# A change to a kernel

A Trainium2 kernel in raw Bass. Each change is traced through the code before it is run; then its result is given, and at the end why.

## The inputs

From the reference program:

~~~python
D_MODEL = 1024
BATCH = 1
SEQ = 512
DEPTH = 1
CTX_LEN = 256
GRID_W = 64
EPS = 1e-6
CHUNK = 128
A_GROUPS = 8
A_WIDTH = 1024
A_GROUP_DIM = A_WIDTH // A_GROUPS
N_HEADS = 16
N_KV_HEADS = 4
HEAD_DIM = 64
B_WIDTH = N_HEADS * HEAD_DIM
KV_WIDTH = N_KV_HEADS * HEAD_DIM
WINDOW = 128
BLOCK = 128
ROPE_BASE = 10000.0
N_EXPERTS = 16
CAPACITY_FACTOR = 2
D_EXPERT = 2048
OFF_U = 0
OFF_VA = OFF_U + A_WIDTH
OFF_Q = OFF_VA + A_WIDTH
OFF_K = OFF_Q + B_WIDTH
OFF_VB = OFF_K + KV_WIDTH
OFF_GATE = OFF_VB + KV_WIDTH
IN_COLS = OFF_GATE + 2 * D_MODEL
N_META = 16
N_DIR = 2
RWKV_HEADS = 8
RWKV_WIDTH = RWKV_HEADS * HEAD_DIM
DECAY_LORA = 64
ICL_LORA = 64
GATE_LORA = 160
LNX_EPS = 64e-5
ATTN_Q_HEADS = 8
ATTN_KV_HEADS = 2
ATTN_GROUP = ATTN_Q_HEADS // ATTN_KV_HEADS
ATTN_Q_WIDTH = ATTN_Q_HEADS * HEAD_DIM
ATTN_KV_WIDTH = ATTN_KV_HEADS * HEAD_DIM
Q_BLOCK = 128
ROPE_THETA = 10000.0
AXIS_DIM = HEAD_DIM // 2
AXIS_FREQS = AXIS_DIM // 2
D_FF = 4 * D_MODEL
NORM_EPS = 1e-6
def setup_inputs(seed=0):
    out = dict(first_inputs(seed))
    for name, value in second_inputs(seed + 1).items():
        if name != "x":
            out[name + "_2"] = value
    for name, value in third_inputs(seed + 2).items():
        if name != "x":
            out[name + "_3"] = value
    return out
def setup_inputs(seed=0):
    import zlib
    import numpy as np
    out = dict(_drawn_inputs(seed))
    spreads = {}
    factors = {'norm1_g': 2.829,
     'b_merge_gate': 8.0,
     'gmlp_ln_g': 4.497,
     'gmlp_ln_b': 8.0,
     'b_spatial': 8.0,
     'attn_sink': 64.0,
     'norm2_g': 3.139,
     'k_norm_g_2': 2.892,
     'pre_norm_3': 8.0,
     'post_norm_3': 8.0,
     'even_conv_b_3': 64.0,
     'ret_gn_3': 200.0,
     'q_a_norm_3': 8.0,
     'kv_a_norm_3': 8.0}
    for name, (base, spread) in spreads.items():
        noise = np.random.default_rng([zlib.crc32(name.encode()), seed]).standard_normal(out[name].shape)
        drawn = base * np.exp(spread * noise) if base else spread * noise
        out[name] = __import__('jax').numpy.asarray(drawn.astype(out[name].dtype))
    for name, factor in factors.items():
        out[name] = (out[name] * factor).astype(out[name].dtype)
    return out
~~~

## The kernel

This version passes the check below. Parts that the changes do not touch are left out, as marked.

~~~python
from contextlib import ExitStack, contextmanager
import numpy as np
import concourse.bass as bass
from concourse import mybir
ALU = mybir.AluOpType
ACT = mybir.ActivationFunctionType
AX = mybir.AxisListType
F32 = mybir.dt.float32
I32 = mybir.dt.int32
P = 128
D = 1024
KC = D // P
# ... lines 13 to 23 left out
NBLK = 9
# ... lines 25 to 54 left out
    before = np.where(a[None] >= a[:, None], 0, neg)
    after = np.where(a[None] <= a[:, None], 0, neg)
# ... lines 57 to 60 left out
    before = [p < f, p > f]
# ... lines 62 to 83 left out
def columns(parts):
    at, where = 0, {}
    for name, a in parts:
        where[name] = (at, at + a.shape[1])
        at += a.shape[1]
    return where, at
# ... lines 90 to 97 left out
        self.sem, self.base, self.sent = sem, 0, 0
    def add(self, by):
        self.sent += by
        return by
# ... lines 102 to 108 left out
        self.engine, self.count = engine, count
# ... lines 110 to 128 left out
        self.psum = ctx.enter_context(nc.psum_tensor("banks", [P, BANKS * 512], F32))
        self.bank = [self.psum[:, 512 * i:512 * i + 512] for i in range(BANKS)]
# ... lines 131 to 145 left out
        self.side = [{k: count(f"side{i}_{k}") for k in ("squared", "summed", "kept", "rooted", "inverse", "spread", "chunk", "shifted", "step")}
                     for i in range(6)]
# ... lines 148 to 165 left out
        self.tiles, self.named, self.issued, self.done = [], {}, 0, 0
# ... lines 167 to 175 left out
        at = self.pcols[name] + i
        return self.param[rows, at:at + 1]
    def use_params(self, which, at=0):
        first = at
# ... lines 180 to 209 left out
        self.slot, self.turn, self.before, last, turns = [], [], [], {}, [0] * slots
# ... lines 211 to 245 left out
class DenseStage:
    def __init__(self, core, jobs, banks=range(BANKS), before=(), lanes=(), loads=(), pool_too=False):
        self.pool_too, self.later = pool_too, 0
        self.core, self.banks, self.before, self.lanes, self.loads = core, list(banks), before, lanes, loads
        self.ready = {}
        self.emptied = {"act": core.read_act, "dve": core.read_dve}
        self.work, self.units, self.first = [], [], {}
        count, full, nb = {"act": 0, "dve": 0}, 0, len(self.banks)
        for name, groups_for in jobs:
            self.first[name] = len(self.units)
            for c0, cw, group in core.named[name]:
                todo = list(groups_for(c0, cw))
                gs = []
                for i, (m, nn, operands, by, evict, *post) in enumerate(todo):
# ... lines 260 to 262 left out
                    unit = dict(m=m, nn=nn, operands=operands, by=by, evict=evict, post=post[0] if post else None, nth=count[by],
                                used=group[-1][0] + 1 if last else None, full=full, bank=core.bank[self.banks[at % nb]],
                                old=self.units[at - nb] if at >= nb else None)
# ... lines 266 to 272 left out
    def after(self, name, i, other, j, by=1):
        self.ready[self.first[name] + i] = [lambda pe, k: self.wait_evicted(pe, other, j + by * k)]
    def wait_evicted(self, engine, name, i):
        unit = self.units[self.first[name] + i]
        sem = self.emptied[unit["by"]]
        engine.wait_ge(sem.sem, sem.at(unit["nth"]))
    def tensor(self, pe):
        core = self.core
        at = 0
        for group, gs in self.work:
            kcs = sum(kc for _, _, kc, _ in group)
            for n, kk0, kc, cw in group:
                core.weight_ready(pe, n)
                w = core.ring_tile(n)
                for i, u in enumerate(gs):
                    out = u["bank"][0:u["m"], 0:u["nn"]]
                    if kk0 == 0 and u["old"]:
                        freed = self.emptied[u["old"]["by"]]
                        pe.wait_ge(freed.sem, freed.at(u["old"]["nth"]))
# ... lines 292 to 305 left out
        core = self.core
# ... lines 307 to 334 left out
        core = self.core
# ... lines 336 to 388 left out
def units_of(x, tokens, read, by="act", post=None, first=0):
# ... lines 390 to 402 left out
class Norm(Side):
    def __init__(self, core, sems, x, kc, tokens, squares, out, gain, n, eps=1e-6, shift=None, square=None, post=None, banks=(0, 2, 6),
                 keep=None, root_at=32):
        self.parted = False
        self.core, self.s, self.x, self.kc, self.tokens, self.squares, self.out = core, core.side[sems], x, kc, tokens, squares, out
        self.gain, self.n, self.eps, self.shift, self.square, self.post = gain, n, eps, shift, square, post
        self.wide = min(4, kc) if kc != 3 else 2
        bank = lambda i: core.psum[:, 512 * i:]
        self.part, self.sums, self.spread = bank(banks[0])[:, 0:tokens], bank(banks[1]), bank(banks[2])[:, 0:tokens]
# ... lines 412 to 414 left out
        sem = self.s["shifted" if self.shift else "chunk"]
# ... lines 416 to 426 left out
        core, s, mm, tokens = self.core, self.s, self.core.nc.tensor.matmul, self.tokens
# ... lines 428 to 444 left out
        core, s, mm, tokens = self.core, self.s, self.core.nc.tensor.matmul, self.tokens
# ... lines 446 to 453 left out
        core, s, nc, tokens = self.core, self.s, self.core.nc, self.tokens
# ... lines 455 to 464 left out
        ins = root(core, self.root[:, 0:full], self.sums[:, 0:full], self.n, self.eps)
# ... lines 466 to 480 left out
        core, s, nc, tokens = self.core, self.s, self.core.nc, self.tokens
# ... lines 482 to 489 left out
        ins = nc.vector.reciprocal(self.root[:, 0:full], self.root[:, 0:full])
# ... lines 491 to 544 left out
class TwoNorms(Side):
    def __init__(self, core, sems, x, squares, gain_squared, gain, out, keeps, root, meta=None):
        self.core, self.s, self.x, self.squares, self.gain_squared, self.gain, self.out = core, core.side[sems], x, squares, gain_squared, gain, out
        self.keeps, self.meta = keeps, meta
        self.part, self.sums, self.second = core.bank[0:2], core.bank[2], core.bank[3]
        self.first, self.both, self.spread_meta = core.bank[5], core.bank[7], core.bank[6][:, SEQ - META:SEQ]
# ... lines 551 to 554 left out
        core, s, mm = self.core, self.s, self.core.nc.tensor.matmul
# ... lines 556 to 581 left out
        core, s, nc = self.core, self.s, self.core.nc
# ... lines 583 to 628 left out
class NormAgain(Side):
    def __init__(self, core, sems, x, root, gain, out):
        self.core, self.s, self.x, self.gain, self.out = core, core.side[sems], x, gain, out
# ... lines 632 to 636 left out
        core, s, mm, ident = self.core, self.s, self.core.nc.tensor.matmul, self.core.c("common", "ident")
# ... lines 638 to 649 left out
class HeadNorm(Side):
    def __init__(self, core, sems, x, chunks, tokens, squares, keep, sel, pick, per, n, eps, gain, out, banks, root, first=None,
                 after=None, scale=None, floor=None):
        self.after, self.scale, self.floor = after, scale, floor
        self.core, self.s, self.x, self.chunks, self.tokens, self.squares, self.keep = core, core.side[sems], x, chunks, tokens, squares, keep
        self.sel, self.pick, self.per, self.n, self.eps, self.gain, self.out, self.root = sel, pick, per, n, eps, gain, out, root
        self.groups = [range(c, min(c + 4, chunks)) for c in range(0, chunks, 4)]
        bank = lambda i: core.psum[:, 512 * i:]
        self.part, self.sums, self.spread = bank(banks[0])[:, 0:tokens], bank(banks[1]), [bank(b)[:, 0:tokens] for b in banks[2:]]
        self.first = first
        tiles = token_tiles(tokens)
        self.col = lambda t, c: (t * chunks + c) * per
    def pe(self, pe):
        core, s, mm, tokens, per = self.core, self.s, self.core.nc.tensor.matmul, self.tokens, self.per
        for i, cs in enumerate(self.groups):
# ... lines 665 to 696 left out
        core, s, nc, tokens = self.core, self.s, self.core.nc, self.tokens
        for i, cs in enumerate(self.groups):
# ... lines 699 to 711 left out
        ins = root(core, self.root[:, 0:self.col(full, 0)], self.sums[:, 0:self.col(full, 0)], self.n, self.eps)
# ... lines 713 to 719 left out
        core, s, nc, tokens = self.core, self.s, self.core.nc, self.tokens
# ... lines 721 to 733 left out
        for at in roots:
# ... lines 735 to 745 left out
class Centre(Side):
    def __init__(self, core, sems, x, chunks, tokens, sel, n, banks):
        self.core, self.s, self.x, self.chunks, self.tokens, self.sel, self.n = core, core.side[sems], x, chunks, tokens, sel, n
        self.sums = [core.psum[:, 512 * b:512 * b + tokens] for b in banks]
    def pe(self, pe):
        core, s = self.core, self.s
# ... lines 752 to 769 left out
class Rope(Side):
    def __init__(self, core, sems, x, chunks, tokens, rot, cos, sin, banks, tmp, first=None):
        self.core, self.s, self.x, self.chunks, self.tokens = core, core.side[sems], x, chunks, tokens
        self.rot, self.cos, self.sin, self.first, self.running = rot, cos, sin, first, {}
# ... lines 774 to 776 left out
        core, s = self.core, self.s
# ... lines 778 to 790 left out
        core, s, nc = self.core, self.s, self.core.nc
# ... lines 792 to 810 left out
        self.side, self.n = side, n
# ... lines 812 to 817 left out
class Exchange(Side):
    def __init__(self, core, sems, x, out, chunks, tokens, banks, first):
        self.core, self.s, self.x, self.out, self.chunks, self.tokens, self.first = core, core.side[sems], x, out, chunks, tokens, first
        self.swapped = [core.psum[:, 512 * b:512 * b + tokens] for b in banks]
    def pe(self, pe):
        core, s = self.core, self.s
        for c in range(self.chunks):
            self.first(pe, c)
            if c >= len(self.swapped):
                pe.wait_ge(s["chunk"].sem, s["chunk"].at(c - len(self.swapped) + 1))
# ... lines 828 to 835 left out
    def dve(self, dve):
        s = self.s
        for c in range(self.chunks):
            dve.wait_ge(s["spread"].sem, s["spread"].at(c + 1))
            self.core.nc.vector.tensor_copy(self.out[:, c, 0:self.tokens],
                                            self.swapped[c % len(self.swapped)]).then_inc(s["chunk"].sem, s["chunk"].add(1))
            yield
def token_groups(x, tokens, c, cw, read, by, c0=0):
# ... lines 844 to 847 left out
def copy_to(core, dst):
    def read(eng, ps, ch, t0, t1):
        to = dst[0:ps.shape[0], ch, t0:t1]
        if eng == "act":
            return core.nc.scalar.copy(to, ps)
        return core.nc.vector.tensor_copy(to, ps)
    return read
def root(core, out, sums, n, eps):
    return core.nc.scalar.activation(out, sums, ACT.Sqrt, scale=1.0 / n, bias=core.eps[eps][0:out.shape[0]])
# ... lines 857 to 866 left out
        self.tensor, self.at = tensor, at
# ... lines 868 to 870 left out
def attention(core, pairs, scale, rows, probs, dv, base=0, gate=None, rest=None):
    nc, ident = core.nc, core.c("common", "ident")
    n, width = len(pairs), rows[0].shape[1] // 2
    row = [[r[:, h * width:(h + 1) * width] for h in range(2)] for r in rows]
# ... lines 875 to 877 left out
        core.att[k] for k in ("s_ready", "s_read", "m_ready", "e_ready", "n_ready", "t_ready", "t_read", "o_ready", "o_read"))
# ... lines 879 to 882 left out
    with core.stage() as block:
        @block.tensor
        def _(pe):
# ... lines 886 to 927 left out
            def values(i):
# ... lines 929 to 933 left out
                def product(h, b):
                    v, kp = heads[h][4][b]
                    at = 512 * h + b * P if b < 4 else TAIL + P * h
                    to = out[64 * h:64 * h + 64, 0:m] if one_pass else out[:, P * h:P * h + m]
                    return nc.tensor.matmul(to, v, (probs if b < 4 else rest)[i % 2][0:kp, at:at + m], start=b == 0, stop=b == len(heads[h][4]) - 1)
# ... lines 939 to 1039 left out
        self.core, self.rows, self.bank, self.at, self.evicted, self.slots = core, rows, bank, at, evicted, slots
    def pe(self, pe):
        core, mm = self.core, self.core.nc.tensor.matmul
# ... lines 1043 to 1059 left out
        self.core, self.va, self.u, self.ws, self.bsB, self.mixed, self.consts, self.sums, self.square = core, va, u, ws, bsB, mixed, consts, sums, square
        self.banks, self.u_ready, self.va_ready = [core.bank[b] for b in banks], u_ready, va_ready
        self.mean, self.var = core.small[:, 24:28], core.small[:, 28:32]
    def pe(self, pe):
        core, m, mm = self.core, self.core.mix, self.core.nc.tensor.matmul
# ... lines 1065 to 1083 left out
        core, m, nc = self.core, self.core.mix, self.core.nc
# ... lines 1085 to 1104 left out
        core, m, nc = self.core, self.core.mix, self.core.nc
# ... lines 1106 to 1147 left out
        self.core, self.silu, self.kept, self.i = core, silu, kept, i
# ... lines 1149 to 1151 left out
        self.bank = banks[len(uses) % len(banks)]
# ... lines 1153 to 1156 left out
        core = self.core
# ... lines 1158 to 1168 left out
        core = self.core
# ... lines 1170 to 1183 left out
        tt, step = self.products.core.nc.vector.tensor_tensor, Chain(dve, self.count)
# ... lines 1185 to 1198 left out
def first_block(core):
    nc, dram = core.nc, core.dram
    X, H, S2, S3, S4, S5, S6 = [s[:, :].rearrange("p (k t) -> p k t", k=KC) for s in core.slab]
    x, h = X[:, :, META:], H[:, :, 0:SEQ]
    flat = [s[:, :] for s in core.slab]
# ... lines 1204 to 1226 left out
    core.weight_limit = core.expert_tile + SLOTS - 1
# ... lines 1228 to 1237 left out
            sp.dma_start(core.area[:, 0:width], dram["first"]).then_inc(at_tables.sem, 16)
# ... lines 1239 to 1408 left out
    both = lambda t, p: t[:, 2 * p:2 * p + 2, :]
# ... lines 1410 to 1455 left out
class RouterInputs(Side):
    def __init__(self, core, wr, gain, shift, gained, row, bank):
        self.core, self.s, self.wr, self.gain, self.shift, self.gained, self.row, self.bank = core, core.side[0], wr, gain, shift, gained, row, bank
    def pe(self, pe):
        pe.wait_ge(self.core.loaded.sem, self.core.loaded.at(16))
        for k in range(KC):
            last = self.core.nc.tensor.matmul(self.bank, self.shift[:, k:k + 1].broadcast_to([P, P]), self.wr[:, k, :], start=k == 0, stop=k == KC - 1)
        last.then_inc(self.s["summed"].sem, self.s["summed"].add(1))
        yield
    def dve(self, dve):
# ... lines 1466 to 1469 left out
        nc.vector.tensor_tensor(self.gained[:, :, 0:EXPERTS], self.wr, self.gain.unsqueeze(2).broadcast_to([P, KC, EXPERTS]), ALU.mult)
# ... lines 1471 to 1473 left out
class Router(Side):
    def __init__(self, core, x, squares, gained, row, outputs):
        self.core, self.x, self.squares, self.gained, self.row, self.outputs, self.s = core, x, squares, gained, row, outputs, core.side[1]
# ... lines 1477 to 1552 left out
    def dve(self, dve):
        core, nc, s = self.core, self.core.nc, self.s
        aff, r, tmax, left, by_expert = self.aff, self.r, self.tmax, self.left, self.by_expert
        by_token = lambda t: t.unsqueeze(2).broadcast_to([P, 4, EXPERTS])
# ... lines 1557 to 1561 left out
        step(nc.vector.tensor_tensor(aff, aff, self.row.unsqueeze(1).broadcast_to([P, 4, EXPERTS]), ALU.add))
        step(nc.vector.tensor_reduce(tmax[:, 0:4], aff, AX.X, ALU.max))
        nc.vector.tensor_tensor(aff, aff, by_token(tmax[:, 0:4]), ALU.subtract).then_inc(core.v2a.sem, core.v2a.add(1))
        dve.wait_ge(core.a2v.sem, core.a2v.at(1))
        step(nc.vector.tensor_reduce(tmax[:, 4:8], aff, AX.X, ALU.add))
# ... lines 1567 to 1579 left out
def experts(core, x, xtok, rank, aff, iota, gain, shift):
# ... lines 1581 to 1598 left out
    ahead_of = [(core.slab[0].rearrange("p (k t) -> p k t", k=KC)[:, :, 0:META], core.dram["meta"]),
                (core.use_params("p2", columns([(n, np.zeros((1, w))) for n, w in PARAMS["p1"]])[1]), core.dram["p2"]),
                (core.area[:, 0:columns(masks)[1]], core.dram["second"])]
# ... lines 1602 to 1605 left out
    with core.stage() as block:
# ... lines 1607 to 1740 left out
        def _(dve):
            def pick(i):
                mine = slice(2 * i, 2 * i + 2)
                by_expert = lambda t: t.rearrange("p t (e s) -> p t e s", e=2)
                all4 = lambda t: t[:, :, mine].unsqueeze(3).broadcast_to([P, 4, 2, CAP])
# ... lines 1746 to 1748 left out
                slots = iota.unsqueeze(1).unsqueeze(1).broadcast_to([P, 4, 2, CAP])
# ... lines 1750 to 1770 left out
            def add(i):
                for ch in range(KC):
                    dve.wait_ge(moe["comb_full"].sem, moe["comb_full"].at(KC * i + ch + 1))
                    if i >= 1:
                        dve.wait_ge(moe["added"].sem, moe["added"].at(KC * (i - 1) + ch + 1))
                    nc.vector.scalar_tensor_tensor(out=x[:, ch, :], in0=CB[ch % 2][:, :], scalar=core.mod[:, 40 + ch, 0:1], in1=x[:, ch, :],
                                                   op0=ALU.mult, op1=ALU.add).then_inc(moe["added"].sem, moe["added"].add(1))
# ... lines 1778 to 1842 left out
class Gates(Side):
    def __init__(self, core, sems, z, weights, g, tokens, shifted):
        self.core, self.s, self.z, self.weights, self.g, self.tokens, self.shifted = core, core.side[sems], z, weights, g, tokens, shifted
        self.units = [(c, a, b) for c in range(4) for a, b in splits_of(tokens)]
    def pe(self, pe):
# ... lines 1848 to 1850 left out
        for i, (c, a, b) in enumerate(self.units):
# ... lines 1852 to 1857 left out
    def act(self, act):
# ... lines 1859 to 1864 left out
        for i, (c, a, b) in enumerate(self.units):
# ... lines 1866 to 1868 left out
    def dve(self, dve):
        for _ in range(len(self.units) + 1):
            yield
def second_block(core):
    nc, dram = core.nc, core.dram
    X, H, S2, S3, S4, S5, S6 = [s.rearrange("p (k t) -> p k t", k=KC) for s in core.slab]
# ... lines 1875 to 1896 left out
    norms = TwoNorms(core, 0, X[:, :, META:], S6[:, :, 0:SEQ], gains[:, 0:8], gains[:, 8:16], H[:, :, META:],
                     [core.rstd[:, 0:SEQ], core.slab[4][:, 0:SEQ]], small[:, 32:48],
                     (X[:, :, 0:META], H[:, :, 0:META], meta_gain, core.work[:, 2 * RW:2 * RW + KC * META].rearrange("p (k t) -> p k t", k=KC)))
# ... lines 1900 to 1928 left out
    goes_on = core.area[:, columns(second_constants())[1]:][:, 0:WIDE]
# ... lines 1930 to 1979 left out
    again = NormAgain(core, 0, X, small[:, 32:48], lambda k: core.col("mix_g", k), H)
# ... lines 1981 to 1995 left out
    def outputs_first(side, last, n):
        pe_steps = side.pe
# ... lines 1998 to 2000 left out
        side.pe = steps
# ... lines 2002 to 2043 left out
    added = lambda dve, p: nc.vector.tensor_tensor(pair_of(X, 2 * p), raw[p % 2], pair_of(X, 2 * p), ALU.add)
    SevenStage(core, [SevenProducts(core, "wo2", lambda k, a, b: ga[:, 4 * k:4 * k + 4, a:b], T, core.slab[5], Carve(core.slab[6]), lambda p: raw[p % 2],
                                    added, "dve", behind=lambda act, p: nc.scalar.activation(pair_of(S3, 2 * p), pair_of(X, 2 * p), ACT.Square))]).run()
# ... lines 2047 to 2056 left out
    loads = [(p3, dram["p3"]), (core.area[:, 0:columns(consts)[1]], dram["third"]), (where.bitcast(I32), dram["positions"].partition_broadcast(P))]
    normed = Norm(core, 0, X, KC, T, S3, H, lambda c: core.col("ffn_g", c), D)
    flat = Carve(spare[:, :, :].rearrange("p k c -> p (k c)"))
    normed_h = core.side[0]["chunk"]
# ... lines 2061 to 2063 left out
    down = DeepProducts(core, "ff2", hidden, T, X, S6, H, ring4, core.rstd[:, 0:T // 2], Carve(core.work), up)
    SevenStage(core, [up, down], before=[normed], loads=loads, lanes=[(10, [Angles(core, 1, where, core.work[:, SEQ:2 * SEQ], len(loads))])]).run()
class SevenStage(DenseStage):
    def __init__(self, core, parts, before=(), lanes=(), loads=(), banks=range(BANKS), pool_too=False):
        self.core, self.parts, self.before, self.lanes, self.loads, self.pool_too = core, parts, before, lanes, loads, pool_too
        self.units = range(sum(4 * part.count for part in parts)) if pool_too else ()
# ... lines 2070 to 2080 left out
class SevenProducts:
# ... lines 2082 to 2123 left out
    def follow(self, done, uses, banks):
# ... lines 2125 to 2135 left out
        totals.update(product=7 * new - finals, sums=0 if self.sums_of else 1, plain=4 * self.plain, plain_read=4 * self.plain, rows=self.count if self.post else 0,
# ... lines 2137 to 2144 left out
    def product_done(self, engine, p, which):
# ... lines 2146 to 2148 left out
        else:
            before = sum(7 - pair[2] for pair in self.pairs[self.plain:p])
            self.after(engine, "product", before + self.ORDER.index(which) + 1)
# ... lines 2152 to 2163 left out
    def product(self, bank, a, b):
        mm, h = self.core.nc.tensor.matmul, self.h
        if self.rows:
            for t in range(2):
                for k in range(h):
                    last = mm(bank[:, t, :], b[:, k, t * P:(t + 1) * P], a[:, k, :], start=k == 0, stop=k == h - 1)
            return last
        for k in range(h):
            last = mm(bank, a[:, k, :], b[:, k, :], start=k == 0, stop=k == h - 1)
        return last
    def pe(self, pe, before):
# ... lines 2175 to 2196 left out
        for p in range(self.plain, self.count):
# ... lines 2198 to 2203 left out
            for at, which in enumerate(self.ORDER):
# ... lines 2205 to 2209 left out
                last = self.product(self.bank[p, which], a, b)
                if which == 3 and final:
                    last.then_inc(core.weight_used.sem, 1)
                else:
                    self.done(last, "product")
# ... lines 2215 to 2341 left out
class DeepProducts:
# ... lines 2343 to 2365 left out
    def product_done(self, engine, i, which):
        if which == 3:
            engine.wait_ge(self.core.weight_used.sem, self.tiles[i][2] + 1)
        else:
            s = self.core.deep["product"]
# ... lines 2371 to 2375 left out
    def pe(self, pe, before):
# ... lines 2377 to 2379 left out
        for i, (q, t, tile, A) in enumerate(self.tiles):
# ... lines 2381 to 2384 left out
            for at, which in enumerate(self.order(i)):
# ... lines 2386 to 2388 left out
                if q and t == 0:
                    after("read", 7 * (q - 1) + self.order(1).index(which) + 1)
# ... lines 2391 to 2400 left out
                else:
                    last.then_inc(s["product"].sem, s["product"].add(1))
                yield
    def act(self, act):
# ... lines 2405 to 2409 left out
        for q in range(4):
            act.wait_ge(s["read"].sem, s["read"].at(7 * q + 7))
            nc.scalar.activation(self.squares[:, 2 * q:2 * q + 2, :], self.out[:, 2 * q:2 * q + 2, :], ACT.Square)
    def dve(self, dve):
# ... lines 2414 to 2442 left out
        for i, (q, t, tile, A) in enumerate(self.tiles):
            X = lambda a, b: self.out[:, 2 * q + a, self.halves[b][0]:self.halves[b][1]]
# ... lines 2445 to 2447 left out
            for at, which in enumerate(self.order(i)):
# ... lines 2449 to 2461 left out
                if t:
                    if which == 4:
                        done(add(X(1, 0), P_(4)), "read")
                    if which == 1:
                        done(nc.vector.tensor_copy(s1, P_(1)), "read")
                        dve.wait_ge(s["read"].sem, s["read"].at(7 * q + 2))
                        add(X(0, 0), s1)
                    if which == 6:
                        done(tt(u2, P_(6), s1, ALU.add), "read")
                        dve.wait_ge(s["read"].sem, s["read"].at(7 * q + 3))
                        add(X(0, 1), u2)
                    if which == 7:
                        done(tt(u3, P_(7), u2, ALU.add), "read")
                        dve.wait_ge(s["read"].sem, s["read"].at(7 * q + 4))
                        add(X(1, 0), u3)
                        add(X(1, 1), u3)
                    if which == 2:
                        done(add(X(0, 0), P_(2)), "read")
                    if which == 5:
                        step(add(X(0, 1), P_(5)))
                        done(add(X(1, 1), P_(5)), "read")
                    if which == 3:
                        done(add(X(0, 1), P_(3)), "read")
# ... lines 2485 to 2500 left out
class RwkvStream:
    def __init__(self, core, i, square, early, late):
        self.AB = core.psum[:, 1024 * i:1024 * i + 1024].rearrange("p (b c) -> p b c", b=2)
        self.flat = core.psum[:, 1024 * i:1024 * i + 1024]
        self.to_act, self.to_dve, self.act_read, self.dve_read, self.dve_step, self.scaled, self.masked = core.tile[i]
        units = lambda t: t.rearrange("p (u t) -> p u t", u=4)
        take = Carve(square)
        self.both = take(512)
        self.DT, self.D = units(self.both[:, 0:256]), units(self.both[:, 256:512])
        self.X, self.M, self.NT, self.raw = (units(take(256)) for _ in range(4))
        self.AU = units(take(512))
        take = Carve(early)
        self.AUin, self.VT = units(take(512)), take(P)
# ... lines 2514 to 2519 stand in the diff
        m = {name: homes[name](size) for name, size in sizes.items()}
        self.AR, self.BK = (m[n].rearrange("p (d j t) -> p d j t", d=2, j=2) for n in ("AR", "BK"))
        self.G, self.Hs = (m[n].rearrange("p (d b c) -> p d b c", d=2, c=64) for n in ("G", "H"))
        self.Rhat, self.Vp = m["Rhat"].rearrange("p (d t) -> p d t", d=2), m["Vp"]
        self.PC = m["PC"].rearrange("p (d b) -> p d b", d=2)
# ... lines 2525 to 2533 left out
LEVELS = (2, 4, 8, 16, 32)
TO_ACT, TO_DVE, ACT_READ, DVE_READ = len(LEVELS) + 2, len(LEVELS) + 2, len(LEVELS) + 2, len(LEVELS) + 3
# ... lines 2536 to 2567 left out
class Factors(Side):
# ... lines 2569 to 2646 left out
    def dve(self, dve):
# ... lines 2648 to 2651 left out
        both_dirs = lambda t: t.unsqueeze(1).broadcast_to([P, 2, T])
# ... lines 2653 to 2703 left out
def recurrence(core, pieces, streams, factors, ahead):
    nc, ident, eye64 = core.nc, core.c("common", "ident"), core.c("common", "eye64")
    head = core.c("common", "head")
    T, L, LAST = TOK2, len(LEVELS), NBLK - 1
    halves = splits_of(T)
    masks = lambda n: core.c("second", n).rearrange("p (d t) -> p d t", d=2)
    strict, upto = masks("strict"), masks("upto")
    level = {b: masks(f"level{b}") for b in (1, 2, 4, 8, 16, 32)}
    half = [slice(0, 64), slice(64, P)]
    home = lambda u, c: half[c]
    away = lambda u, c: half[1 - c] if u else half[c]
# ... lines 2715 to 2720 stand in the diff
            if c0 <= c < c0 + n:
                return pieces[p], slice(t0 + LB * (c - c0), t0 + LB * (c - c0) + LB)
    scan_bank = core.bank[6]
    r = core.rwkv
    plan = RwkvPlan(len(pieces), len(streams))
    pre_at, scan_at = [], []
# ... lines 2727 to 2745 left out
    with core.stage() as block:
# ... lines 2747 to 2752 left out
        def _(pe):
# ... lines 2754 to 2773 left out
            def tiles(st, start, jobs):
                yield from idle_until(0, start)
                for i, parts in enumerate(jobs):
                    W, cs = P, range(2)
                    act_read = lambda n: pe.wait_ge(st.act_read.sem, st.act_read.at(ACT_READ * i + n))
                    dve_read = lambda n: pe.wait_ge(st.dve_read.sem, st.dve_read.at(DVE_READ * i + n))
                    def products(pairs_of, target=lambda u, c: half[c]):
                        for j, lhsT, rhs in pairs_of:
                            for d in range(2):
                                for c in cs:
                                    for h in range(2):
                                        w, tok = tokens_of(parts, c)
                                        side = {"a": w.AR[half[h], d, 0, tok], "r": w.AR[half[h], d, 1, tok],
                                                "b": w.BK[half[h], d, 0, tok], "k": w.BK[half[h], d, 1, tok]}
# ... lines 2788 to 2806 stand in the diff
                    if i >= 1:
                        act_read(0)
                        dve_read(0)
                    products(((1, "a", "b"), (0, "b", "a"), (2, "k", "a")))
                    last = products(((3, "b", "a"),), away)
                    last.then_inc(st.to_act.sem, st.to_act.add(1))
# ... lines 2813 to 2817 left out
                        p, t0, _, _ = parts[0]
                        nc.tensor.transpose(st.flat[:, 2 * P:3 * P], pieces[p].Vp[:, t0:t0 + P], ident)
                    else:
                        for p, t0, _, c in parts:
                            mm(st.flat[half[c], 2 * P:3 * P], pieces[p].Vp[:, t0:t0 + LB], ident, start=True, stop=True)
                    for d, (a, b), to in ((0, (0, 64), home), (0, (64, P), lambda u, c: away(2, c)), (1, (0, P), lambda u, c: away(1, c))):
# ... lines 2824 to 2837 stand in the diff
                            dve_read(2 + l)
                            pe.wait_ge(st.masked.sem, st.masked.at((L - 1) * i + l + 1))
                            if l == 0:
                                for u in range(4):
                                    for c in cs:
                                        mm(st.flat[away(u, c), 448 + P * u:512 + P * u], st.NT[half[c], u, :], st.VT[half[c], half[u // 2]],
                                           start=True, stop=True)
                            if l in (1, 2):
# ... lines 2846 to 2852 stand in the diff
                    yield
                    act_read(L + 1)
                    products(((0, "b", "r"), (1, "k", "r"))).then_inc(st.to_dve.sem, st.to_dve.add(1))
                    yield
                    dve_read(L + 2)
                    for k in range(12):
                        for c in cs:
# ... lines 2860 to 2876 left out
        def _(act):
# ... lines 2878 to 2880 left out
            def tiles(st, start, jobs):
                yield from idle_until(0, start)
                for i, parts in enumerate(jobs):
                    W, cs = P, range(2)
                    full = lambda n: act.wait_ge(st.to_act.sem, st.to_act.at(TO_ACT * i + n))
                    read = lambda ins: ins.then_inc(st.act_read.sem, st.act_read.add(1))
# ... lines 2887 to 2889 left out
                    nc.scalar.copy(st.X, crossed[:, :, 0:64])
                    nc.scalar.copy(by_unit(st.AUin)[:, :, :, 0:64], st.flat[:, 0:256].rearrange("p (d h c) -> p h d c", d=2, h=2))
                    read(nc.scalar.copy(st.VT, st.flat[:, 256:384]))
                    yield
                    for l in range(1, L):
                        yield
                        full(2 + l)
                        ins = nc.scalar.copy(st.X, crossed[:, :, 0:64])
# ... lines 2898 to 2901 left out
                        read(ins)
                        yield
                    yield
                    full(L + 2)
                    read(nc.scalar.copy(st.AU, crossed))
# ... lines 2907 to 2919 left out
                    read(ins)
# ... lines 2921 to 2923 left out
        def _(pool):
# ... lines 2925 to 2928 left out
            def tiles(st, start, jobs):
                yield from idle_until(0, start)
                for i, parts in enumerate(jobs):
                    W = P
# ... lines 2933 to 2935 left out
                    if i >= 1:
                        pool.wait_ge(st.to_act.sem, st.to_act.at(TO_ACT * (i - 1) + 5))
                    for p, t0, n, c in parts:
                        w, b = pieces[p], t0 // LB
                        for d in range(2):
                            ins = tt(st.BKc[:, :, d, LB * c:LB * (c + n)].rearrange("p j (b l) -> p j b l", l=LB),
                                     w.BK[:, d, :, t0:t0 + LB * n].rearrange("p j (b l) -> p j b l", l=LB),
                                     w.PC[:, d, b:b + n].unsqueeze(1).unsqueeze(3).broadcast_to([P, 2, n, LB]), ALU.mult)
                    ins.then_inc(st.scaled.sem, st.scaled.add(1))
                    yield
                    for l in range(L - 1):
                        pool.wait_ge(st.to_act.sem, st.to_act.at(TO_ACT * i + 2 + l))
                        tt(by_unit(st.M)[0:W], by_unit(st.raw)[0:W], of(level[LEVELS[l + 1]], W),
# ... lines 2949 to 2955 left out
        def _(dve):
# ... lines 2957 to 2968 left out
            def tiles(st, start, jobs):
                yield from idle_until(0, start)
                for i, parts in enumerate(jobs):
                    W, cs = P, range(2)
                    full = lambda k: dve.wait_ge(st.to_dve.sem, st.to_dve.at(TO_DVE * i + k))
                    x_done = lambda k: dve.wait_ge(st.to_act.sem, st.to_act.at(TO_ACT * i + k))
                    read = lambda ins: ins.then_inc(st.dve_read.sem, st.dve_read.add(1))
                    product = lambda j: st.AB[0:W, :, j * P:(j + 1) * P].rearrange("p h (d t) -> p h d t", d=2)
                    tile_step = Chain(dve, st.dve_step)
                    if i >= 1:
# ... lines 2979 to 2985 stand in the diff
                    tt(by_unit(st.M)[0:W], product(0), of(level[2], W), ALU.mult)
                    nc.vector.tensor_copy(by_unit(st.raw)[0:W], product(0))
                    read(tt(by_unit(st.NT)[0:W], product(2), of(strict, W), ALU.mult))
                    yield
# ... lines 2990 to 2997 stand in the diff
                    tt(by_unit(st.RB)[0:W], product(0), of(upto, W), ALU.mult)
                    read(tt(by_unit(st.RK)[0:W], product(1), of(upto, W), ALU.mult))
                    yield
                    full(L + 2)
                    for p, t0, n, c0 in parts:
                        w = pieces[p]
# ... lines 3004 to 3011 left out
                    read(ins)
# ... lines 3013 to 3046 left out
class Angles(Side):
    def __init__(self, core, sems, where, ang, loads):
        self.core, self.s, self.where, self.ang, self.loads = core, core.side[sems], where, ang, loads
# ... lines 3050 to 3090 left out
def third_block(core, out):
# ... lines 3092 to 3139 left out
    gated = core.side[5]["step"]
# ... lines 3141 to 3164 left out
    def added(y, squares, i):
        return Norm(core, 0, y, KC, SEQ, squares, y, lambda k: core.col("post", KC * i + k), D,
                    post=lambda k: nc.vector.tensor_tensor(x[:, k, :], x[:, k, :], y[:, k, :], ALU.add))
# ... lines 3168 to 3176 left out
    normed_h = core.side[1]["chunk"]
# ... lines 3178 to 3182 left out
    for side, c0 in ((latents[0], 0), (latents[1], 3)):
        side.x_ready = lambda act, k, c0=c0: latent.pair_done(act, (c0 + k) // 2)
# ... lines 3185 to 3238 left out
class Retention(Side):
# ... lines 3240 to 3303 left out
    def dve(self, dve):
        core, r, nc = self.core, self.core.ret, self.core.nc
        by4 = lambda t: t.rearrange("p (m i) -> p m i", m=4)
        for n in range(4):
            dve.wait_ge(r["keys_turned"].sem, r["keys_turned"].at(n + 1))
            nc.vector.tensor_tensor(self.kz.rearrange("p (h c) -> p h c", h=8), self.kv.rearrange("p (h c) -> p h c", h=8),
                                    self.zeta.unsqueeze(2).broadcast_to([P, 8, 64]), ALU.mult).then_inc(r["keys_read"].sem, r["keys_read"].add(1))
# ... lines 3311 to 3373 left out
def laid_out(inputs):
# ... lines 3375 to 3378 left out
    arrays = {
# ... lines 3380 to 3383 left out
        "p1": np.ascontiguousarray(np.concatenate([
            chunks(c2), chunks(x["b_ada"]), chunks(x["norm1_g"]), chunks(x["b_merge_gate"]), chunks(x["norm2_g"]),
            chunks(x["final_g"]), np.broadcast_to(x["attn_sink"], (P, 16)), chunks(x["gmlp_ln_g"]), chunks(x["gmlp_ln_b"])], 1)),
# ... lines 3387 to 3400 left out
~~~

## The check

Each version is built for the chip and then run in the instruction-level simulator with its race detector on. The run must end, and the outputs must be finite and agree with the reference within bounds. A version can fail by a data race, a semaphore race, a deadlock, NaN or inf, wrong values, a read of memory that it has not written, or a refusal by the build. The simulator fills memory that was never written with NaN and refuses most reads of bytes that still belong to an earlier tile.

## Change 1, to the kernel above

~~~diff
--- before.py
+++ after.py
@@ -2514,6 +2514,10 @@
         self.BT, self.KT = (take(256).rearrange("p (d c) -> p d c", d=2) for _ in range(2))
         self.BKc = late.rearrange("p (j d t) -> p j d t", j=2, d=2)
         self.RB, self.RK = self.D, self.X
+    def changed(self, unit, b):
+        return self.flat[:, 192 + 32 * unit:224 + 32 * unit].rearrange("p (n b) -> p n b", b=b)
+    def columns(self, units, b, e):
+        return self.both[:, 0:64 * units].rearrange("p (q e n s b) -> p q e n s b", e=2, n=32 // b, s=2, b=b)[:, :, e, :, 1 - e, :]
 class RwkvSlot:
     def __init__(self, homes):
         sizes = {"AR": 4 * WIDE, "BK": 4 * WIDE, "G": 2 * NBLK * 64, "H": 2 * NBLK * 64, "Rhat": 2 * WIDE, "Vp": WIDE, "PC": 2 * NBLK}
@@ -2715,6 +2719,7 @@
     by_unit = lambda t: t.rearrange("p (h d) t -> p h d t", h=2)
     of = lambda mask, W: mask[0:W].unsqueeze(1).broadcast_to([W, 2, 2, 64])
     blocks = lambda t: t.rearrange("p (b l) -> p b l", l=LB)
+    side_of = lambda t, b, side: t.rearrange("p (n e b) -> p n e b", e=2, b=b)[:, :, side, :]
     last_piece = lambda parts: max(p for p, _, _, _ in parts)
     def tokens_of(parts, c):
         for p, t0, n, c0 in parts:
@@ -2788,19 +2793,21 @@
                                         last = mm(st.AB[target(2 * h + d, c), h, j * P + d * 64:j * P + d * 64 + 64], side[lhsT], side[rhs],
                                                   start=True, stop=True)
                         return last
-                    def crossing(first, every, n, lhsT, rhs, source, target):
+                    def crossing(first, every, n, lhsT, rhs, source, target, swapped=0):
                         for u in (1, 0, 2, 3):
                             for c in cs:
-                                last = mm(st.flat[target(u, c), first + every * u:first + every * u + n], lhsT[source(u, c), u, :], rhs[source(u, c), u, :],
-                                          start=True, stop=True)
+                                last = mm(st.flat[target(u, c), first + every * u:first + every * u + n], lhsT[source(u, c), u, :],
+                                          rhs[source(u, c), u ^ swapped, :], start=True, stop=True)
                         return last
-                    def both_updates():
-                        for ud, ut in ((1, 0), (2, 1), (3, 2), (0, 3)):
-                            for c in cs:
-                                mm(st.flat[home(ud, c), 448 + 64 * ud:512 + 64 * ud], st.DT[away(ud, c), ud, :], st.X[away(ud, c), ud, :], start=True, stop=True)
-                            for c in cs:
-                                last = mm(st.flat[away(ut, c), 192 + 64 * ut:256 + 64 * ut], st.X[away(ut, c), ut, :], st.DT[away(ut, c), ut, :],
-                                          start=True, stop=True)
+                    def update_of_D(u, b):
+                        for c in cs:
+                            last = mm(st.changed(4 + (u ^ 1), b)[home(u, c)], st.DT[away(u, c), u, :], side_of(st.X[away(u, c), u, :], b, u % 2),
+                                      start=True, stop=True)
+                        return last
+                    def update_of_DT(u, b):
+                        for c in cs:
+                            last = mm(st.changed(u, b)[away(u, c)], st.X[away(u, c), u, :], side_of(st.DT[away(u, c), u, :], b, 1 - u % 2),
+                                      start=True, stop=True)
                         return last
                     if last_piece(parts):
                         pe.wait_ge(r["ready"].sem, r["ready"].at(last_piece(parts)))
@@ -2824,14 +2831,18 @@
                         for c in cs:
                             w, tok = tokens_of(parts, c)
                             mm(st.flat[to(0, c), d * P + a:d * P + b], w.AR[:, d, 0, tok], ident[:, a:b], start=True, stop=True)
-                    crossing(384, P, 64, st.M, st.D, home, away).then_inc(st.to_act.sem, st.to_act.add(1))
+                    crossing(384, P, 64, st.M, st.D, home, away, swapped=1).then_inc(st.to_act.sem, st.to_act.add(1))
                     yield
                     for l in range(L):
                         act_read(1 + l)
+                        b = LEVELS[l]
                         if l < L - 1:
-                            last = both_updates()
+                            for ud, ut in ((1, 0), (2, 1), (3, 2), (0, 3)):
+                                update_of_D(ud, b)
+                                last = update_of_DT(ut, b)
                         else:
-                            last = crossing(192, 64, 64, st.X, st.DT, away, away)
+                            for u in (1, 0, 2, 3):
+                                last = update_of_DT(u, b)
                         last.then_inc(st.to_dve.sem, st.to_dve.add(1))
                         yield
                         if l < L - 1:
@@ -2846,7 +2857,7 @@
                                 pe.wait_ge(st.scaled.sem, st.scaled.at(i + 1))
                                 for d in range(2):
                                     nc.tensor.transpose(st.flat[:, P * d:P * d + P], st.BKc[:, l - 1, d, :], ident)
-                            crossing(384, P, 64, st.M, st.D, home, away).then_inc(st.to_act.sem, st.to_act.add(1))
+                            crossing(384, P, 64, st.M, st.D, home, away, swapped=1).then_inc(st.to_act.sem, st.to_act.add(1))
                             yield
                     dve_read(L + 1)
                     crossing(384, P, P, st.DT, st.AUin, away, home).then_inc(st.to_act.sem, st.to_act.add(1))
@@ -2979,7 +2990,7 @@
                         dve.wait_ge(st.act_read.sem, st.act_read.at(ACT_READ * i))
                     x_done(1)
                     for d in range(2):
-                        tt(by_unit(st.D)[0:W, :, d, :], product(1)[:, :, d, :], level[1][0:W, 1 - d].unsqueeze(1).broadcast_to([W, 2, 64]), ALU.mult)
+                        tt(by_unit(st.D)[0:W, :, 1 - d, :], product(1)[:, :, d, :], level[1][0:W, 1 - d].unsqueeze(1).broadcast_to([W, 2, 64]), ALU.mult)
                     tile_step(tt(by_unit(st.DT)[0:W], product(3), of(level[1], W), ALU.mult))
                     tt(st.both[0:W].rearrange("p (u t) -> p u t", u=8), st.both[0:W].rearrange("p (u t) -> p u t", u=8),
                        eye64[0:W].unsqueeze(1).broadcast_to([W, 8, 64]), ALU.add)
@@ -2990,8 +3001,12 @@
                     yield
                     for l in range(L):
                         full(1 + l)
-                        n = 512 if l < L - 1 else 256
-                        read(tt(st.both[:, 0:n], st.both[:, 0:n], st.flat[:, 192:192 + n], ALU.add))
+                        b, n = LEVELS[l], 8 if l < L - 1 else 4
+                        change = st.flat[:, 192:192 + 32 * n].rearrange("p (q e n b) -> p q e n b", e=2, n=32 // b, b=b)
+                        for e in range(2):
+                            old = st.columns(n, b, e)
+                            ins = tt(old, old, change[:, :, e], ALU.add)
+                        read(ins)
                         yield
                         yield
                     full(L + 1)
~~~

### Trace

1. The hunks in order.
- `RwkvStream`: `changed(unit, b)` is a 32-column PSUM window at `192 + 32*unit`. `columns(units, b, e)` is a strided view of `both`.
- Helper `side_of`: takes one side of each pair of b-wide blocks.
- `crossing` gains `swapped`. `both_updates` becomes `update_of_D` and `update_of_DT`, with narrower rhs and outputs.
- The first `crossing(384, ...)` and the per-level one read `D` at slot `u ^ 1`. The level loop issues the new updates.
- DVE first masks: `D` of direction d goes to slot `1 - d`.
- DVE level loop: two strided adds replace one flat add, and `read` sits on the second.

2. Are the `D` slots consistent? Unit u = 2h+d. DVE writes `by_unit(st.D)[0:W, :, 1 - d, :]`, which is slot u^1. The printed readers of `D` are the two crossings, both with `swapped=1`, so u=1 reads slot 0, u=0 slot 1, u=2 slot 3 and u=3 slot 2. The last crossing reads `AUin` with swapped=0, and `AUin` was not moved. The `eye64` add covers all eight slots. Slots agree in the printed lines.

3. Do the change windows meet the columns added to? `DT` unit u writes `changed(u, b)` from side `1 - u % 2`. `columns` takes slot parity e, side 1-e, and slot u has e = u%2, so the side is 1-u%2. For `D` of unit u, slot 4+(u^1) has parity 1-u%2, so DVE uses side u%2, and the matmul took `side_of(st.X..., b, u % 2)`. Both match.

4. Are the skipped columns truly zero in the update? The mask form `before = [p < f, p > f]` gives, for direction 0, `DT` rows earlier than columns. An off-diagonal update of `DT` then fills columns on side 1 = 1-d; `D`, its transpose, fills side 0 = d. Direction 1 mirrors this. The exact `level` tables are not printed, but the structure of the M, D and DT masks fits. `M` carries `level[2]` at l=0 and `LEVELS[0]` is 2; Pool then installs `LEVELS[l + 1]`. The algebra holds.

5. Shapes. l=0: b=2, n=16, 16*2=32 columns, and 64 = 16*2*2. Middle, l=2: b=8, n=4. l=4: b=32, n=1, DT only, `n = 4`, giving 128 change columns. The DVE views are [P, 4, 16, 2] at l=0 on both sides: three free dims. One input is in SBUF, one in PSUM, output fp32 in SBUF. Legal. The matmul out is [64, n, b], contiguous and 32 columns wide; the rhs is strided in SBUF. Legal.

6. Is every PSUM word that DVE reads written? Levels 0 to 3 read 192..447. DT writes 192..319 for units 0..3 and D writes slots 4..7, 320..447. Level 4 reads 192..319. Both partition halves are covered by c=0,1. Nothing stale is read.

7. Semaphores. `to_dve` is incremented once per level, on the last `update_of_DT`; PE matmuls complete in program order. `dve_read` rises once per level, on the second add. DVE is strict FIFO and the two adds touch disjoint columns. The counts L+2 and L+3 hold. The VT products at 448+P*u follow `dve_read(2 + l)`. No race of engines appears here.

8. Which banks do the updates now use? `st.flat` spans two banks of 512 floats. Before, D of units 1, 2, 3 went to 512..703, in the second bank; D of unit 0 went to 448..511 and DT to 192..447, in the first. Now D's windows are 320..447, so all eight outputs are in the first bank. Does a row-tile conflict arise?

9. Run (ud, ut) = (1, 0) at l=0. `away` is `half[1 - c] if u else half[c]`; `home` is `half[c]`.
- D u=1, c=0: operands on partitions 64..127, output partitions 0..63, columns 352..383 or, by slot 4+(1^1)=4, 320..351.
- D u=1, c=1: operands 0..63, output 64..127, same columns.
- DT u=0, c=0: operands 0..63, output 0..63, columns 192..223.
- DT u=0, c=1: operands 64..127, output 64..127, same columns.
The slot is 4, so the D columns are 320..351.

10. The four matmuls occupy four disjoint 64x64 tiles of the array: (64,0), (0,64), (0,0), (64,64). The Trainium skill, under TensorE: Matmul & The Clock Gate, states that matmuls in distinct tiles run concurrently, starting about 4 ns apart. D c=0 and DT c=0 come from different row tiles and both write partitions 0..63 of the first bank; likewise the c=1 pair on 64..127. PSUM — Partial Sum Buffer states that two TensorE writes from different row tiles of one tiling mode into one bank × quadrant at once raise the collision error, and that software must keep them apart; disjoint columns do not help.

11. Does something order them? Within a level the only wait is `act_read(1 + l)` ahead of the first update; `then_inc` comes after all sixteen matmuls. In-order start and finish does not stop the overlap. Nothing closes it.

12. Was the same overlap in the passing code? Old first-bank writes at this point: DT always has source away and target away, and D u=0 has source half[c] and target half[c], so row equals column throughout. The crossed ones, D u=1,2,3, had source half[1-c] and target half[c], all in the second bank. So each bank × quadrant saw one row tile. The M crossing splits alike: u=0 at 384 matched, u=1..3 at 512 and up crossed. `products` puts row half h in bank h. The old layout kept row tiles apart by bank, and the change removes that.

13. Middle trip: (2,1) and (3,2) repeat the pattern, D u=2 c=0 from rows 64..127 to 0..63 beside DT u=1 c=1 from rows 0..63 to 0..63. In pair (0,3) D is matched, but it follows DT u=2 and D u=3, the latter crossed. Level 4 has only DT, row equals column: clean.

14. Weighing: algebra, slots, shapes, coverage and semaphore counts hold. The certain change is that matmuls of different row tiles now write one bank × quadrant with no wait between, at levels 0 to 3 of each tile. The forecast is a PSUM bank conflict reported as a data race, met at the first level of the first tile. The remaining doubt is whether the checker models row-tile overlap between two TensorE writes.

Verdict before the run: it fails with a data race (chance of passing: 23 in 100).

### Result

The version failed with a data race.

~~~text
PsumBankConflict: PSUM bank conflict (core 0): PE WRITE(banks) and the earlier PE WRITE(banks) both use PSUM bank 0, partitions 0-31, and nothing orders them: the earlier instruction is PE instruction #4514 and engine PE is only synchronized with PE instructions through #4480. PSUM collision: two Tensor Engine matmuls from different row tiles (stationary operands at SBUF partitions 64 and 0, tiling mode 64x64) write the same PSUM bank quadrant (partitions 0-63 and 0-63) without ordering. The PE array runs different row tiles of one tiling mode concurrently; on trn2 this is NRT error 1004 (PSUM_COLLISION) at 4 or more fp32 columns per matmul and silently wrong sums at 1-2 columns.
Prior Instruction I-9865 :  PE Matmult wait:S[of_this_stage18]>=9 out=[dt.float32@banks_set+320:[[4096, 64], [1, 32]]] in=[dt.float32@slabs_set+1905812:[[29568, 64], [4, 16], [1, 2]], dt.float32@slabs_set+1905298:[[29568, 64], [1, 64]]] start_tensor_calc=True stop_tensor_calc=True tile_size=(64, 64) tile_position=(64, 0) 
Current Instruction I-9867 :  PE Matmult out=[dt.float32@banks_set+192:[[4096, 64], [1, 32]]] in=[dt.float32@slabs_set+12884:[[29568, 64], [4, 16], [1, 2]], dt.float32@slabs_set+13394:[[29568, 64], [1, 64]]] start_tensor_calc=True stop_tensor_calc=True tile_size=(64, 64) tile_position=(0, 0) 
~~~

## Trying a fix

Steps 8 to 13 found this fault. The prior write at banks_set+320, tile position (64, 0), is D of unit 1, c=0; the current one at +192, position (0, 0), is DT of unit 0, c=0. Both hit bank 0. `changed` must put crossed D units 1 to 3 back in the second bank.

~~~diff
--- before.py
+++ after.py
@@ -2516,5 +2516,6 @@
         self.RB, self.RK = self.D, self.X
     def changed(self, unit, b):
-        return self.flat[:, 192 + 32 * unit:224 + 32 * unit].rearrange("p (n b) -> p n b", b=b)
+        at = 192 + 64 * (unit ^ 1)
+        return self.flat[:, at:at + 32].rearrange("p (n b) -> p n b", b=b)
     def columns(self, units, b, e):
         return self.both[:, 0:64 * units].rearrange("p (q e n s b) -> p q e n s b", e=2, n=32 // b, s=2, b=b)[:, :, e, :, 1 - e, :]
@@ -3003,8 +3004,8 @@
                         full(1 + l)
                         b, n = LEVELS[l], 8 if l < L - 1 else 4
-                        change = st.flat[:, 192:192 + 32 * n].rearrange("p (q e n b) -> p q e n b", e=2, n=32 // b, b=b)
+                        change = st.flat[:, 192:192 + 64 * n].rearrange("p (q e z n b) -> p q e z n b", e=2, z=2, n=32 // b, b=b)
                         for e in range(2):
                             old = st.columns(n, b, e)
-                            ins = tt(old, old, change[:, :, e], ALU.add)
+                            ins = tt(old, old, change[:, :, 1 - e, 0], ALU.add)
                         read(ins)
                         yield
~~~

Each window stays 32 columns wide but starts at `192 + 64 * (unit ^ 1)`. DT and D of unit 0 stay below column 512, all with matching row and output halves; D of units 1 to 3 starts at 512, 576 and 640, all crossed. DVE reads the same windows through index `1 - e`, inside the old 192..703 range, with unchanged counts. What remains is the new five-factor view and any error in the mask algebra that the race hid. Chance of passing: 86 in 100.

The patched version passed the check.

The run confirms that the 32-column updates, the strided views and the counts pass together, though the patched version was not run on a chip. The patch cures the fault by bank placement and adds no wait, so the array tiles may still overlap. It gives up only the packed layout: windows start 64 columns apart across both banks. The printed lines show no other place to mend, and the mask algebra is supported by this run alone.

## Why change 1 failed

The deciding rule is in the message and, in the Trainium skill, on the page PSUM — Partial Sum Buffer: different row tiles of one tiling mode must not write one bank × quadrant at once, and disjoint columns do not help. In-order completion of matmuls is not a wait between them. Before the change, the base `448 + 64 * ud` protected these lines: it put every crossed D product at column 512 or above. A chip would be harmed too, by error 1004, since each matmul writes 32 columns (not run).

The trace in hindsight. The forecast was right. Steps 8 to 10 decided it and hold: they name the very pair that the message reports. Step 9 first offered 352..383 as well, then settled on 320..351, which the message confirms. Step 4 rested on the left-out `level` tables; the patched version keeps that algebra and passed, so its doubt is settled for the simulator. Step 14's doubt whether the checker models row-tile overlap is settled by the message: it does. The further pairs in step 13 were not reached by the failing run; the patched layout separates them too.

To carry over. When PSUM outputs of matmuls that use only part of the array's rows are moved, recompute bank, output quadrant and operand start partition for each one. Two matmuls from different row tiles of one tiling mode, with nothing between them that makes the second wait for the first, must not write the same bank quadrant, even on disjoint columns.
